# A change to a kernel

A Trainium2 kernel in Tile for eight cores. Each change is traced through the code before it is run; then its result is given, and at the end why.

## The inputs

From the reference program:

~~~python
D_MODEL = 2048
BATCH = 1
SEQ = 512
DEPTH = 1
CHUNK = 64
Q_BLOCK = 128
SB_HEAD_DIM = 64
SB_WIDTH = D_MODEL // 2
SB_HEADS = SB_WIDTH // SB_HEAD_DIM
CONV_GROUP_DIM = 64
CONV_WIDTH = D_MODEL // 4
CONV_GROUPS = CONV_WIDTH // CONV_GROUP_DIM
CONV_KERNEL = 31
SG_HEAD_DIM = 128
SG_WIDTH = D_MODEL // 4
SG_HEADS = SG_WIDTH // SG_HEAD_DIM
SG_CHUNK = 128
D_MIX = SB_WIDTH + CONV_WIDTH + SG_WIDTH
D_IN_PROJ = 3 * SB_WIDTH + 2 * CONV_WIDTH + 2 * SG_WIDTH
D_FF = ((8 * D_MODEL // 3 + 255) // 256) * 256
FFN_CONV_KERNEL = 3
EPS = 1e-6
kernel_name = 'hybrid_sb_conformer_sgmlp_block'
_first_inputs = setup_float32
_narrow_inputs = setup_float32
~~~

The reference program's inputs, by name, type and shape, before any split over the cores:

~~~text
x: bfloat16 [1, 512, 2048]
mix_norm: bfloat16 [1, 2048]
w_in: bfloat16 [1, 2048, 5120]
conv_w: bfloat16 [1, 31, 512]
conv_b: bfloat16 [1, 512]
conv_ln_g: bfloat16 [1, 512]
conv_ln_b: bfloat16 [1, 512]
sg_v_norm: bfloat16 [1, 512]
sg_w: bfloat16 [1, 4, 128, 128]
sg_b: bfloat16 [1, 4, 128]
merge_norm: bfloat16 [1, 2048]
w_out: bfloat16 [1, 2048, 2048]
ffn_norm: bfloat16 [1, 2048]
w_gate: bfloat16 [1, 2048, 5632]
w_up: bfloat16 [1, 2048, 5632]
ffn_conv_w: bfloat16 [1, 3, 5632]
ffn_conv_b: bfloat16 [1, 5632]
w_down: bfloat16 [1, 5632, 2048]
final_norm: bfloat16 [2048]
~~~

## The kernel

This version passes the check below. Parts that the changes do not touch are left out, as marked.

~~~python
from concourse import mybir
import concourse.bass as bass
from contextlib import ExitStack
BF = mybir.dt.bfloat16
F32 = mybir.dt.float32
F32R = mybir.dt.float32r
ACT = mybir.ActivationFunctionType
ALU = mybir.AluOpType
AX = mybir.AxisListType
ET = mybir.EngineType
EPS = 1e-6
KT = 16
CH = 256
PAD = 16
def input_shard_spec():
    a = ("core_a", "core_b", "hbm")
    return {
        "w_gate": (None, None, a),
        "w_up": (None, None, a),
        "w_down": (None, a, None),
        "w_out": (None, None, a),
        "ffn_norm": (None, a),
# ... lines 23 to 29 left out
class Merge:
    LAT = 0.17
    def __init__(self, banks=8):
        self.free = {}
        self.events = {}
        self.chains = []
        self.banks = banks
    def add(self, prio, gen):
        self.chains.append([prio, len(self.chains), gen, 0.0, None, None, None])
# ... lines 39 to 57 left out
        live = [c for c in self.chains if self._advance(c)]
# ... lines 59 to 98 left out
def kernel(tc, ins, outs):
    nc = tc.nc
    out = outs[0]
    V, S, T, G, SY = nc.vector, nc.scalar, nc.tensor, nc.gpsimd, nc.sync
    groups = [list(range(8))]
    S.preload_act_table_set("natural_log_exp_and_others")
    pid = nc.partition_id()
    head = pid // 2
    par = pid % 2
    with tc.sbuf_pool(name="cst", bufs=1) as cp, tc.sbuf_pool(name="wts", bufs=1) as wp, \
# ... lines 109 to 111 left out
        sa = stg.enter_context(tc.sbuf_pool(name="sa", bufs=1))
        late.enter_context(tc.manual_schedule(engines={ET.PE, ET.Activation, ET.DVE, ET.Pool, ET.SP}))
        def ps(name, dt=F32, n=512):
            return pp.tile([128, n], dt, name=name, tag="ps")
        x_in, w_in = ins["x"], ins["w_in"]
        xr = [sa.tile([128, 2048], BF, name=f"xrow{t}") for t in range(2)]
        xrow = xr * 2
        stg0 = sa.tile([16, 128], BF, name="stg0")
        stg1 = sa.tile([36, 64], BF, name="stg1")
        stg2 = sa.tile([4, 128], BF, name="stg2")
        stg3 = sa.tile([24, 128], BF, name="stg3")
        gv = cp.tile([128, 128], BF, name="gv")
        sgb = cp.tile([128, 128], BF, name="sgb")
        sgw = sa.tile([128, 128], BF, name="sgw")
        fg8 = sa.tile([8, 256], BF, name="fg8")
        r_cw, r_cb, r_lg, r_lb, r_mc, NR = 1, 0, 32, 33, 34, 35
        r_fn, r_ms, r_mg = 0, 2, 3
        G.memset(stg3[:], 0.0)
        def ld(out_, in_):
            SY.dma_start(out=out_, in_=in_)
        def ld_x(t):
            ld(xrow[t][:], x_in[0, 128 * t:128 * t + 128, :])
        def new_w(name):
            return sa.tile([128, KT, 128], BF, name=name)
        def ld_w(w, o, c, n):
            ld(w[:, :, o:o + n], w_in[0, :, bass.ds(c, n)].rearrange("(k p) c -> p k c", p=128))
        w_cv, w_q, w_k, w_u, w_v, w_vv = (new_w(f"w{i}") for i in range(6))
        fcw, fcb = ins["ffn_conv_w"], ins["ffn_conv_b"]
        ld_x(0)
        ld(stg0[:], ins["mix_norm"][0].rearrange("(k p) -> k p", p=128))
        ld(stg1[r_cw:r_cw + 31, :], ins["conv_w"][0])
        ld_x(1)
# ... lines 144 to 152 left out
        ld_w(w_k, 0, pid * 128 + 1024, 128)
        ld(stg2[r_fn:r_fn + 2, :], ins["ffn_norm"][0].rearrange("(k p) -> k p", p=128))
        ld(sgw[:], ins["sg_w"][0, bass.ds(head, 1), :, :].rearrange("o i j -> (o i) j"))
        ld_w(w_u, 0, head * 128 + 4096, 128)
        ld(gv[:], ins["sg_v_norm"][0:1, bass.ds(head * 128, 128)].to_broadcast([128, 128]))
        ld(sgb[:], ins["sg_b"][0, bass.ds(head, 1), :].to_broadcast([128, 128]))
        ld_w(w_v, 0, head * 128 + 4608, 128)
        recent = []
        def bulk(out_, in_):
            d = SY.dma_start(out=out_, in_=in_)
            if len(recent) >= 3:
                tc.add_manual_dep(d.ins, recent[-3].ins.name,
                                  mybir.DependencyInfo(mybir.DependencyClass.Sync, mybir.DependencyReason.DATA),
                                  reason="bound the bulk loads in flight")
            recent.append(d)
        xo = ap.tile([128, 4, 256], BF, name="xo")
        wo_a = wp.tile([128, 8, 256], BF, name="wo_a")
        wo_b = wp.tile([128, 4, 256], BF, name="wo_b")
        wo_c = wp.tile([128, 4, 256], BF, name="wo_c")
        wo = ins["w_out"]
        wg = [wp.tile([128, KT, n], BF, name=f"wg{i}") for i, n in enumerate((384, 320))]
        wu = [wp.tile([128, KT, n], BF, name=f"wu{i}") for i, n in enumerate((384, 320))]
        def loads():
            yield ("ev", "xp01", "xp11", "sq0", "sq1")
            ld_x(2)
            ld_w(w_vv, 0, pid * 128 + 2048, 128)
            for k in range(3):
                ld(stg3[5 * k:5 * k + 5, :], fcw[0, k, 0:640].rearrange("(j p) -> j p", p=128))
            ld_x(3)
            ld(stg3[15:18, 0:64], fcw[0, :, 640:704])
            ld(stg3[18:23, :], fcb[0, 0:640].rearrange("(j p) -> j p", p=128))
            bulk(xo[:], x_in[0, :, bass.ds(pid * 256, 256)].rearrange("(t p) c -> p t c", p=128))
            ld(stg3[23:24, 0:64], fcb[0:1, 640:704])
            ld(fg8[:], ins["final_norm"].rearrange("(b c) -> b c", c=256))
            bulk(wo_b[:], wo[0, 1024:1536, :].rearrange("(p f) c -> p f c", f=4))
            bulk(wo_c[:], wo[0, 1536:2048, :].rearrange("(k p) c -> p k c", p=128))
            bulk(wo_a[:], wo[0, 0:1024, :].rearrange("(k p) c -> p k c", p=128))
            for i, (c0, n) in enumerate(((0, 384), (384, 320))):
                for w, nm in ((wg, "w_gate"), (wu, "w_up")):
                    for q in range(4):
                        bulk(w[i][:, 4 * q:4 * q + 4, :],
                             ins[nm][0, 512 * q:512 * q + 512, c0:c0 + n].rearrange("(k p) c -> p k c", p=128))
            yield ("set", "loads")
        ident = cp.tile([128, 128], BF, name="ident")
        G.memset(ident[:], 1.0)
        G.affine_select(out=ident[:], in_=ident[:], pattern=[[-1, 128]], compare_op=ALU.is_equal, fill=0.0, base=0, channel_multiplier=1)
        identf = cp.tile([128, 128], F32, name="identf")
        neg = cp.tile([128, 128], BF, name="neg")
        G.memset(neg[:], 0.0)
        G.affine_select(out=neg[:], in_=neg[:], pattern=[[1, 128]], compare_op=ALU.is_gt, fill=-1e38, base=0, channel_multiplier=-1)
        trif = sa.tile([128, 128], F32, name="trif")
        G.memset(trif[:], -1.0)
        G.affine_select(out=trif[:], in_=trif[:], pattern=[[-1, 128]], compare_op=ALU.is_ge, fill=0.0, base=0, channel_multiplier=1)
        tri = cp.tile([128, 128], F32R, name="tri")
        negonef = sa.tile([128, 128], F32, name="negonef")
        G.memset(negonef[:], -1.0)
        negone = cp.tile([128, 128], F32R, name="negone")
        ones = cp.tile([128, 128], BF, name="ones")
        G.memset(ones[:], 1.0)
        j128 = cp.tile([128, 128], BF, name="j128")
        G.memset(j128[:], 1.0 / 128)
        bm = cp.tile([128, 128], BF, name="bm")
# ... lines 215 to 217 left out
        cbm = sa.tile([128, 128], F32, name="cbm")
        cmat = sa.tile([128, 64], F32, name="cmat")
        m8 = cp.tile([128, 128], F32, name="m8")
        G.memset(m8[:], 1.0)
        G.affine_select(out=m8[:], in_=m8[:], pattern=[[-8, 16], [0, 8]], compare_op=ALU.is_ge, fill=0.0, base=0, channel_multiplier=1)
        G.affine_select(out=m8[:], in_=m8[:], pattern=[[8, 16], [0, 8]], compare_op=ALU.is_ge, fill=0.0, base=7, channel_multiplier=-1)
        epsc = cp.tile([128, 1], F32, name="epsc")
        G.memset(epsc[:], EPS)
        zeroc = cp.tile([128, 1], F32, name="zeroc")
        G.memset(zeroc[:], 0.0)
        sel8 = cp.tile([8, 128], BF, name="sel8")
        G.memset(sel8[:], 1.0)
        G.affine_select(out=sel8[:], in_=sel8[:], pattern=[[0, 16], [1, 8]], compare_op=ALU.is_equal, fill=0.0, base=0, channel_multiplier=-1)
        sel16 = cp.tile([8, 128], BF, name="sel16")
        G.memset(sel16[:], 1.0)
        G.affine_select(out=sel16[:], in_=sel16[:], pattern=[[1, 8], [0, 16]], compare_op=ALU.is_equal, fill=0.0, base=0, channel_multiplier=-1)
        m16 = cp.tile([128, 8, 16], F32, name="m16")
        own = cp.tile([128, 8], F32, name="own")
        gT = cp.tile([128, 16], F32, name="gT")
        cc_ = cp.tile([128, 28], F32, name="cc_")
        rsc = [cp.tile([128, 2], F32, name=f"rsc{c}") for c in range(2)]
        rsu = [ap.tile([128, 128], F32, name=f"rsu{c}") for c in range(2)]
        sq4 = cp.tile([128, 8], F32, name="sq4")
        rsel = [cp.tile([128, 1], F32, name=f"rsel{c}") for c in range(2)]
        rsb = [ap.tile([128, CH], F32, name=f"rsb{c}") for c in range(2)]
        dC0 = ap.tile([128, 8, 516], BF, name="dC0")
        cv_ = cp.tile([128, 36], F32, name="cv_")
        coef = cp.tile([128, 32], F32, name="coef")
        toep = cp.tile([128, 32, 64], BF, name="toep")
        bcen = cp.tile([128, 1], F32, name="bcen")
        sgwT = cp.tile([128, 128], BF, name="sgwT")
        fg = cp.tile([128, 256], F32, name="fg")
        fg2 = cp.tile([128, 256], F32, name="fg2")
        hT = [sa.tile([128, KT, CH], BF, name=f"hT{c}") for c in range(2)]
        qT = [ap.tile([128, CH], BF, name=f"qT{c}") for c in range(2)]
        kT = [ap.tile([128, CH], BF, name=f"kT{c}") for c in range(2)]
        vv = [ap.tile([128, 2, 128], BF, name=f"vv{c}") for c in range(2)]
        ht = ap.tile([128, PAD + 256], BF, name="ht")
        G.memset(ht[:, 0:PAD], 0.0)
        pS = [ap.tile([128, CH], BF, name=f"pS{c}") for c in range(2)]
        pG = [ap.tile([128, 128], BF, name=f"pG{c}") for c in range(2)]
        pB = [ap.tile([64, CH], BF, name=f"pB{c}") for c in range(2)]
        dS = [ap.tile([128, 8, CH], BF, name=f"dS{c}") for c in range(2)]
        dG = [ap.tile([128, 8, 128], BF, name=f"dG{c}") for c in range(2)]
        dB = [ap.tile([128, 4, CH], BF, name=f"dB{c}") for c in range(2)]
        halo = [ap.tile([128, 6, 2], F32, name=f"halo{c}") for c in range(3)]
# ... lines 264 to 267 left out
        def open_cc(n, dests):
            nonlocal cc, sems
            if cstack[0] is not None:
                cstack[0].close()
            cstack[0] = ExitStack()
            cc = cstack[0].enter_context(tc.collective(replica_groups=groups, sems=n, shared_outs=dests))
            sems = list(cc.sems)
        def send(out_, src, **kw):
            s = sems.pop(0)
            inc = cc.remote_dma_broadcast_einops(out_, src, remote_sem=s, **kw)
            cc.wait_inc(s, inc, acquire=[out_])
        def rsqrt_(out_, in_, tmp, scale=1.0):
            S.activation(tmp, in_, ACT.Ln, bias=epsc[0:in_.shape[0]], scale=scale)
            S.activation(out_, tmp, ACT.Exp, scale=-0.5)
        def cpy(e, out_, in_, scale=None):
            if e == "A":
                S.activation(out_, in_, ACT.Copy, scale=1.0 if scale is None else scale)
            elif scale is None:
                V.tensor_copy(out_, in_)
            else:
                V.tensor_scalar(out_, in_, scale, None, ALU.mult)
        def mf(n):
            return n / 1950.0
        def mm(n):
            return n / 2400.0
        def col(r):
            return cc_[:, r:r + 1]
# ... lines 295 to 384 left out
        def rows(t, at):
            c = t // 2
            if t > 1:
                yield ("ev", "loads", f"sq{t - 1}")
            yield ("at", at)
            sq = sa.tile([128, 2048], BF, name="sq", tag="sq")
            if c == 0:
                yield ("A", 1.9)
                S.activation(sq[:], xrow[t][:], ACT.Square, accum_out=rsc[c][:, t % 2:t % 2 + 1])
            else:
                for i in range(4):
                    yield ("A", 0.55)
                    S.activation(sq[:, 512 * i:512 * i + 512], xrow[t][:, 512 * i:512 * i + 512], ACT.Square,
                                 accum_out=sq4[:, 4 * (t % 2) + i:4 * (t % 2) + i + 1])
                yield ("D", 0.1)
                V.tensor_reduce(rsc[c][:, t % 2:t % 2 + 1], sq4[:, 4 * (t % 2):4 * (t % 2) + 4], AX.X, ALU.add)
            yield ("set", f"sq{t}")
        def rsum(c):
            yield ("ev", f"sq{2 * c}", f"sq{2 * c + 1}")
            yield ("A", 0.4)
            rsqrt_(rsc[c][:], rsc[c][:], rsc[c][:], 1.0 / 2048)
            yield ("set", f"rsc{c}")
            yield ("D", 0.4)
            dg = tp.tile([128, CH], F32R, name="dg", tag="t1", bufs=4)
            for t in range(2):
                V.tensor_scalar(dg[:, 128 * t:128 * t + 128], identf[:], rsc[c][:, t:t + 1], -1.0, ALU.mult, ALU.mult)
            V.tensor_copy(rsel[c][:], rsc[c][:, bass.ds(par, 1)])
            yield ("P", 0.45, 1)
            p = ps("rsp")
            T.matmul(p[:, 0:CH], lhsT=negone[:], rhs=dg[:], start=True, stop=True)
            yield ("D", 0.36)
            V.tensor_copy(rsb[c][:], p[:, 0:CH])
            V.tensor_copy(rsu[c][:], rsb[c][:, bass.ds(par * 128, 128)])
            yield ("free", 1)
            yield ("set", f"rsb{c}")
        def xpose(t, at):
            c, cs = t // 2, slice(128 * (t % 2), 128 * (t % 2) + 128)
            yield ("ev", "gT", *(["loads"] if t > 1 else []))
            yield ("at", at)
            ks = []
            for b in range(2):
                yield ("P", 8 * mm(128) * (2 if c == 0 else 1), 1)
                p = ps("xps", BF, 1024)
                for kk in range(8):
                    T.transpose(p[:, kk * 128:kk * 128 + 128], xrow[t][:, (8 * b + kk) * 128:(8 * b + kk) * 128 + 128], ident[:])
                yield ("set", f"xp{t}{b}")
                ks.append(p)
            for b, o in ((0, 0), (0, 4), (1, 0), (1, 4)):
                p = ks[b]
                e = yield ("X", 1.04, 0.62)
                if e == "D":
                    V.tensor_tensor(hT[c][:, 8 * b + o:8 * b + o + 4, cs], p[:, 128 * o:128 * (o + 4)].rearrange("p (k t) -> p k t", k=4),
                                    gT[:, 8 * b + o:8 * b + o + 4].unsqueeze(2).to_broadcast([128, 4, 128]), ALU.mult)
                else:
                    for kk in range(o, o + 4):
                        S.activation(hT[c][:, 8 * b + kk, cs], p[:, kk * 128:kk * 128 + 128],
                                     ACT.Copy, scale=gT[:, 8 * b + kk:8 * b + kk + 1])
                if o:
                    yield ("free", 1)
                else:
                    yield ("lat", -0.9)
            yield ("lat", 0.2)
            yield ("set", f"hT{t}")
        def xsel(c):
            yield ("ev", f"hT{2 * c}", f"hT{2 * c + 1}")
            yield ("D", 0.6)
            xs = sa.tile([128, KT, 128], BF, name="xs", tag="xs")
            xs_t[c] = xs
            V.tensor_copy(xs[:], hT[c][:, :, bass.ds(par * 128, 128)])
            yield ("set", f"xs{c}")
        xs_t = {}
        def acc(p, w, lhs, rhs, n, first=True):
            for k4 in range(0, KT, 4):
                yield ("P", 4 * mm(n)) if k4 else ("P", 4 * mm(n), 1 if first else 0)
                if k4 == 0 and first:
                    p.append(ps(w))
                for k in range(k4, k4 + 4):
                    T.matmul(p[0][:, 0:n] if first else p[0][:, 128:128 + n],
                             lhsT=lhs(k), rhs=rhs(k), start=k == 0, stop=k == KT - 1)
        def proj(c, w, name):
            p = []
            yield from acc(p, name, lambda k: w[:, k, :], lambda k: hT[c][:, k, :], CH)
            return p[0]
        def qkv(c, at):
            yield ("ev", f"hT{2 * c}", f"hT{2 * c + 1}")
            yield ("at", at)
            p = yield from proj(c, w_q, "qps")
            yield ("set", f"pq{c}")
            yield ("ev", f"rsb{c}")
            yield ("D", 0.42)
            V.scalar_tensor_tensor(qT[c][:], p[:, 0:CH], 0.125, rsb[c][:], ALU.mult, ALU.mult)
            yield ("free", 1)
            yield ("set", f"q{c}")
        def kproj(c, at):
            yield ("ev", f"hT{2 * c}", f"hT{2 * c + 1}")
            yield ("at", at)
            p = yield from proj(c, w_k, "kps")
            yield ("set", f"pk{c}")
            yield ("ev", f"rsb{c}")
            yield ("D", 0.36)
            V.tensor_tensor(kT[c][:], p[:, 0:CH], rsb[c][:], ALU.mult)
            yield ("free", 1)
            yield ("set", f"k{c}")
        def vproj(c, at):
            yield ("ev", f"hT{2 * c}", f"hT{2 * c + 1}")
            yield ("ev", "loads")
            yield ("at", at)
            p = []
            yield from acc(p, "vvps", lambda k: hT[c][:, k, 0:128], lambda k: w_vv[:, k, :], 128)
            yield from acc(p, "", lambda k: hT[c][:, k, 128:256], lambda k: w_vv[:, k, :], 128, False)
            yield ("set", f"pv{c}")
            for t in range(2):
                e = yield ("X", 0.26, 0.22)
                cpy(e, vv[c][:, t, :], p[0][:, 128 * t:128 * t + 128], rsc[c][:, t:t + 1])
            yield ("free", 1)
            yield ("set", f"v{c}")
        def att_head(c, h, st):
# ... lines 502 to 523 left out
            for b, blk in enumerate(banks):
                o = tot[b]
                yield ("D", 0.12 + o / 960)
                e1 = tp.tile([128, 512], F32, name="e1", tag="e1", bufs=6)
# ... lines 528 to 535 left out
            for b, blk in enumerate(banks):
                o = tot[b]
                yield ("D", 0.12 + o / 960)
                spt = tp.tile([128, 512], F32R, name="spt", tag="e1", bufs=6)
# ... lines 540 to 554 left out
            for b, blk in enumerate(banks):
                o = tot[b]
                yield ("A", 0.16 + o / 1400)
                w_ = tp.tile([128, 512], BF, name="w_", tag="w_", bufs=4)
# ... lines 559 to 572 left out
        def att_tail(c, st):
            yield ("ev", f"av{c}0", f"av{c}1", "cc")
            ops = st["ops"]
            yield ("A", 0.36)
            sq = tp.tile([128, CH], BF, name="asq", tag="sqb", bufs=3)
            S.activation(sq[:], ops[:, 0:CH], ACT.Square)
            yield ("P", mm(CH) + 0.1, 1)
            mps = ps("mps")
            T.matmul(mps[:, 0:CH], lhsT=bm[:], rhs=sq[:], start=True, stop=True)
            rs = tp.tile([128, CH], F32, name="ars", tag="t1", bufs=4)
            yield ("A", 0.75)
            rsqrt_(rs[:], mps[:, 0:CH], rs[:])
            yield ("D", 0.42)
            V.scalar_tensor_tensor(pS[c][:], ops[:, 0:CH], col(r_ms), rs[:], ALU.mult, ALU.mult)
            yield ("free", 2)
            yield ("set", f"pS{c}")
        def conv(c, at):
            yield ("ev", f"hT{2 * c}", f"hT{2 * c + 1}")
# ... lines 591 to 593 left out
            yield ("ev", f"rsb{c}")
            yield ("D", 0.56)
            e = tp.tile([64, CH], F32, name="ce", tag="t1", bufs=4)
            V.tensor_tensor(e[:], p[64:128, 0:CH], rsb[c][64:128, :], ALU.mult)
            V.tensor_scalar(e[:], e[:], -40.0, None, ALU.max)
# ... lines 599 to 603 left out
            V.tensor_tensor(e[:], e[:], rsb[c][0:64, :], ALU.mult)
# ... lines 605 to 617 left out
            sq = tp.tile([128, 128], BF, name="csq", tag="csq")
# ... lines 619 to 623 left out
            rs = tp.tile([128, 128], F32, name="crs", tag="crs")
# ... lines 625 to 627 left out
            yn = tp.tile([128, 128], F32, name="cyn", tag="cyn")
            V.scalar_tensor_tensor(yn[:], y[:, 0:128], bcen[:], rs[:], ALU.add, ALU.mult)
            V.tensor_scalar(yn[:], yn[:], cv_[:, r_lg:r_lg + 1], cv_[:, r_lb:r_lb + 1], ALU.mult, ALU.add)
            e2 = tp.tile([128, 128], F32, name="ce2", tag="ce2")
# ... lines 632 to 640 left out
            sq2 = tp.tile([128, 128], BF, name="csq2", tag="csq")
# ... lines 642 to 646 left out
            rs2 = tp.tile([128, 128], F32, name="crs2", tag="crs")
# ... lines 648 to 654 left out
        def sgu(c, at):
            yield ("ev", f"hT{2 * c}", f"hT{2 * c + 1}")
# ... lines 657 to 664 left out
            yield ("ev", f"rsb{c}")
            x = tp.tile([128, CH], F32, name="gx", tag="t1", bufs=4)
            g = tp.tile([128, CH], F32, name="gg", tag="gg", bufs=1)
            e = tp.tile([128, CH], F32, name="ge", tag="t1", bufs=4)
            yield ("D", 0.6)
            V.tensor_tensor(x[:, 0:128], p[:, 0:128], rsu[c][:], ALU.mult)
            V.tensor_scalar(x[:, 128:256], p[:, 128:256], rsel[c][:, 0:1], None, ALU.mult)
            yield ("free", 1)
            yield ("A", 0.36)
            S.activation(g[:], x[:], ACT.Square)
            yield ("D", 0.75)
            V.tensor_scalar(g[:], g[:], 0.044715, 1.0, ALU.mult, ALU.add)
            V.tensor_tensor(g[:], g[:], x[:], ALU.mult)
# ... lines 678 to 683 left out
            V.tensor_tensor(g[:], e[:], x[:], ALU.mult)
            yield ("A", 0.7)
            sq = tp.tile([128, 128], BF, name="gsq", tag="gsq")
            ss = tp.tile([128, 2], F32, name="gss", tag="gss")
# ... lines 688 to 690 left out
            vn = tp.tile([128, 128], BF, name="vn", tag="vn")
# ... lines 692 to 697 left out
            y = tp.tile([128, 128], F32, name="gy", tag="gy")
# ... lines 699 to 702 left out
            sq2 = tp.tile([128, 128], BF, name="gsq2", tag="gsq")
# ... lines 704 to 708 left out
            rs = tp.tile([128, 128], F32, name="grs", tag="crs")
# ... lines 710 to 715 left out
        late_t = {"dC": [dC0], "pC": [ap.tile([128, 516], BF, name=f"pC{c}") for c in range(2)],
                  "x1t": [ap.tile([128, 256], F32, name=f"x1t{t}") for t in range(4)],
                  "rs2b": rsb}
        def switch():
            yield ("ev", "pq1", "pk1", "pv1", "pc1", "pu1", "loads")
            stg.close()
            sb = late.enter_context(tc.sbuf_pool(name="sb", bufs=1, reuse_waits="tile"))
            L = late_t
            L["act"] = [sb.tile([128, 6, CH], BF, name=f"act{c}") for c in range(2)]
            L["dR"] = [sb.tile([128, 8, 256], BF, name=f"dR{t}")[:] for t in range(2)] + [d[:] for d in dS]
            L["dO"] = [sb.tile([128, 8, 256], BF, name=f"dO{t}")[:] for t in range(2)]
            L["dO"] += [dC0[:, :, 256 * t:256 * t + 256] for t in range(2)]
            L["dC"].append(sb.tile([128, 8, 516], BF, name="dC1"))
            L["wgu"] = sb.tile([128, KT, 128], BF, name="wgu")
            L["pt"] = [sb.tile([128, 2048], BF, name=f"pt{t}") for t in range(2)] * 2
            L["wd"] = [sb.tile([128, 2048], BF, name=f"wd{j}") for j in range(6)]
            G.memset(L["wd"][5][64:128, :], 0.0)
            for c in range(2):
                G.memset(L["act"][c][64:128, 5, :], 0.0)
            for j in range(6):
                n = 128 if j < 5 else 64
                bulk(L["wd"][j][0:n, :], ins["w_down"][0, 128 * j:128 * j + n, :])
            yield ("set", "sb")
        def comm():
            open_cc(7, [d[:] for d in dB + dG + dS + [dC0]])
            yield ("set", "cc1")
            yield ("ev", "sb", *[f"tx_{k}{c}" for k in ("conv", "sg", "pS") for c in range(2)], "tx_pC0")
            open_cc(1, [late_t["dC"][1][:]])
            yield ("set", "cc2")
            yield ("ev", "tx_pC1", "up05", "wo11")
            open_cc(8, [dC0[:]] + late_t["dR"] + late_t["dO"][:2])
            yield ("set", "cc3")
        def sender(k, kind, c):
            yield ("ev", f"cc{k}", f"{kind}{c}")
            yield ("G", 0.1)
            tx(kind, c)
            yield ("set", f"tx_{kind}{c}")
        def tx(kind, c):
            if kind == "conv":
                send(dB[c][:], pB[c][:], repeat="R (a b) t -> S (R a) b t", sizes={"b": 4})
            elif kind == "sg":
                send(dG[c][:], pG[c][:], repeat="R p f -> S p R f")
            elif kind == "pS":
                send(dS[c][:], pS[c][:], repeat="R p f -> S p R f")
            elif kind == "pC":
                send(late_t["dC"][c][:], late_t["pC"][c][:], repeat="R p f -> S p R f")
            elif kind == "pt3":
                if c == 0:
                    shared.append(sems.pop(0))
                shared.append(cc.remote_dma_broadcast_einops(
                    late_t["dR"][3][32 * c:32 * c + 32, :, :],
                    late_t["pt"][3][:, 512 * c:512 * c + 512].rearrange("p (b c) -> p b c", c=256),
                    remote_sem=shared[0], rearrange="R (S t) b c -> S (b t) R c", sizes={"b": 2}))
                if c == 3:
                    cc.wait_inc(shared[0], sum(shared[1:]), acquire=[late_t["dR"][3]])
            elif kind == "po" and c == 3:
                send(late_t["dO"][c], po_t[c][:], repeat="R (b t) c -> S (t b) R c", sizes={"b": 8})
            elif kind == "pt":
                send(late_t["dR"][c], late_t["pt"][c][:].rearrange("p (b c) -> p b c", c=256),
                     rearrange="R (S t) b c -> S (t b) R c")
            else:
                send(late_t["dO"][c], po_t[c][:], repeat="R p c -> S p R c")
        x1f_t, po_t, fps, shared = {}, {}, {}, []
        def wout(c):
            L = late_t
# ... lines 781 to 807 left out
            for m in range(2):
                yield ("A", 0.36)
                sq = tp.tile([128, CH], BF, name="wsq", tag="sqb", bufs=3)
# ... lines 811 to 821 left out
            V.tensor_copy(L["pC"][c][:, 512:514], sp[:, 0:2])
            V.tensor_tensor(L["pC"][c][:, 514:516], sp[:, 0:2], L["pC"][c][:, 512:514], ALU.subtract)
            yield ("free", 1)
            yield ("set", f"pC{c}")
            for m in range(2):
                e = yield ("X", 0.36, 0.36)
                f = tp.tile([128, CH], F32, name="x1f", tag="t1", bufs=4)
# ... lines 829 to 840 left out
        def scale(c):
            L = late_t
            yield ("ev", f"tx_pC{c}")
            yield ("lat", 4.8)
            ss = tp.tile([128, 2], F32, name="fss", tag="fss")
# ... lines 846 to 850 left out
            dg = tp.tile([128, CH], F32R, name="dg", tag="t1", bufs=4)
# ... lines 852 to 854 left out
            p = ps("rsp")
            T.matmul(p[:, 0:CH], lhsT=negone[:], rhs=dg[:], start=True, stop=True)
            yield ("D", 0.36)
            V.tensor_copy(L["rs2b"][c][:], p[:, 0:CH])
            yield ("free", 1)
            yield ("set", f"rs2b{c}")
        def wslice(w, j):
            return w[j // 3], 128 * (j % 3)
        def wgu():
            yield ("ev", "sb")
            yield ("at", 58.0)
            for o, w in ((0, wg), (64, wu)):
                yield ("D", 0.6)
                V.tensor_copy(late_t["wgu"][:, :, o:o + 64], w[1][:, :, 256:320])
            yield ("set", "wgu")
        def up_pe(c):
            L = late_t
            yield ("ev", f"tx_pC{c}")
            yield ("lat", 4.6)
            def hk(k):
                return L["dC"][c][:, k // 2, 256 * (k % 2):256 * (k % 2) + 256]
# ... lines 876 to 893 left out
        def up_post(c):
            L = late_t
            yield ("ev", f"rs2b{c}", "cf", "sb")
            for j in range(6):
# ... lines 898 to 904 left out
                gs = tp.tile([128, 2 + CH], F32, name="gs", tag="gs", bufs=3)
# ... lines 906 to 910 left out
                cv = tp.tile([128, CH], F32, name="cv", tag="cv", bufs=2)
# ... lines 912 to 916 left out
                u = tp.tile([128, CH], F32, name="fu", tag="fu", bufs=2)
# ... lines 918 to 935 left out
        def down(t):
            L = late_t
# ... lines 938 to 955 left out
        def down_post(t):
            L = late_t
# ... lines 958 to 976 left out
        def final(t):
            L = late_t
            yield ("ev", f"tx_pt{t}" if t < 3 else "tx_pt33")
            yield ("lat", 3.5 if t < 3 else 2.6)
            if t < 3:
                p = tp.tile([128, 256], F32, name="rsum", tag="fu", bufs=2)
                for i in range(0, 256, 64):
                    yield ("D", 0.6)
                    V.tensor_reduce(p[:, i:i + 64], L["dR"][t][:, :, i:i + 64].rearrange("p r c -> p c r"), AX.X, ALU.add)
# ... lines 986 to 991 left out
            sq = tp.tile([128, 256], BF, name="osq", tag="sqb", bufs=3)
            ss = tp.tile([128, 2], F32, name="oss", tag="oss")
# ... lines 994 to 1000 left out
            po = tp.tile([128, 256], BF, name="po", tag="po")
# ... lines 1002 to 1013 left out
        mg = Merge()
        mg.add(0, prep())
        for t in range(4):
            mg.add(4 + 10 * (t // 2), rows(t, (4.0, 5.6, 22.4, 26.8)[t]))
            mg.add(2 + 10 * (t // 2), xpose(t, (4.2, 5.9, 22.8, 27.2)[t]))
        for c in range(2):
            st = {}
            pr = 3 + 10 * c
            mg.add(pr - 1, rsum(c))
            mg.add(pr - 1, xsel(c))
            mg.add(pr, conv(c, 9.4))
            mg.add(pr, qkv(c, 12.3))
            mg.add(pr, kproj(c, 15.2))
            mg.add(pr, sgu(c, 21.0))
            mg.add(pr, vproj(c, 25.5))
# ... lines 1029 to 1032 left out
        for k, kind, cs in ((1, "conv", (0, 1)), (1, "sg", (0, 1)), (1, "pS", (0, 1)), (1, "pC", (0,)), (2, "pC", (1,)),
# ... lines 1034 to 1053 left out
~~~

## The check

Each version is built for the chip and then run in the instruction-level simulator with its race detector on. The run must end, and the outputs must be finite and agree with the reference within bounds. A version can fail by a data race, a semaphore race, a deadlock, NaN or inf, wrong values, a read of memory that it has not written, or a refusal by the build. The simulator fills memory that was never written with NaN and refuses most reads of bytes that still belong to an earlier tile. Tile gives a tile its slot at its first write; tiles of one tag take their slots in the order in which the code first writes them, while other ready work may be reordered; a deadlock over slots is found when the kernel is built. The race detector takes semaphore waits and drains, with what follows from them, as order. Queue order serves between TensorE's matmuls and transposes, except in the row-tile case below; on another engine it does not order a compute instruction's write after an earlier compute instruction's read, whatever the distance. It also counts as data races, when nothing orders them, two engines on one PSUM bank and 32-partition quadrant, reads included; two matmuls from different row tiles of one tiling mode into one bank and quadrant; and two Pool instructions in which different Q7 cores both read or both write the same 16 partitions, the cores being counted from each operand's start partition. A wait on an engine's compute instruction covers its earlier compute instructions. Most reads of SBUF or PSUM bytes last written under another tensor's name are refused, padding included.

## Change 1, to the kernel above

~~~diff
--- before.py
+++ after.py
@@ -114,8 +114,7 @@
         def ps(name, dt=F32, n=512):
             return pp.tile([128, n], dt, name=name, tag="ps")
         x_in, w_in = ins["x"], ins["w_in"]
-        xr = [sa.tile([128, 2048], BF, name=f"xrow{t}") for t in range(2)]
-        xrow = xr * 2
+        xown = sa.tile([128, 1024], BF, name="xown")
         stg0 = sa.tile([16, 128], BF, name="stg0")
         stg1 = sa.tile([36, 64], BF, name="stg1")
         stg2 = sa.tile([4, 128], BF, name="stg2")
@@ -128,19 +127,17 @@
         r_fn, r_ms, r_mg = 0, 2, 3
         G.memset(stg3[:], 0.0)
         def ld(out_, in_):
-            SY.dma_start(out=out_, in_=in_)
-        def ld_x(t):
-            ld(xrow[t][:], x_in[0, 128 * t:128 * t + 128, :])
+            return SY.dma_start(out=out_, in_=in_)
         def new_w(name):
             return sa.tile([128, KT, 128], BF, name=name)
         def ld_w(w, o, c, n):
-            ld(w[:, :, o:o + n], w_in[0, :, bass.ds(c, n)].rearrange("(k p) c -> p k c", p=128))
+            return ld(w[:, :, o:o + n], w_in[0, :, bass.ds(c, n)].rearrange("(k p) c -> p k c", p=128))
         w_cv, w_q, w_k, w_u, w_v, w_vv = (new_w(f"w{i}") for i in range(6))
         fcw, fcb = ins["ffn_conv_w"], ins["ffn_conv_b"]
-        ld_x(0)
         ld(stg0[:], ins["mix_norm"][0].rearrange("(k p) -> k p", p=128))
+        for c in range(2):
+            ld(xown[64 * c:64 * c + 64, :], x_in[0, bass.ds(pid * 32 + 256 * c, 32), :].rearrange("t (h c) -> (t h) c", h=2))
         ld(stg1[r_cw:r_cw + 31, :], ins["conv_w"][0])
-        ld_x(1)
         ld(stg1[r_cb:r_cb + 1, :], ins["conv_b"][0:1, :])
         ld(stg1[r_lg:r_lg + 1, :], ins["conv_ln_g"][0:1, :])
         ld_w(w_cv, 0, pid * 64 + 3072, 64)
@@ -150,13 +147,6 @@
         ld_w(w_q, 0, pid * 128, 128)
         ld(stg2[r_ms:r_ms + 1, :], ins["merge_norm"][0:1, bass.ds(pid * 128, 128)])
         ld(stg2[r_mg:r_mg + 1, :], ins["merge_norm"][0:1, bass.ds(head * 128 + 1536, 128)])
-        ld_w(w_k, 0, pid * 128 + 1024, 128)
-        ld(stg2[r_fn:r_fn + 2, :], ins["ffn_norm"][0].rearrange("(k p) -> k p", p=128))
-        ld(sgw[:], ins["sg_w"][0, bass.ds(head, 1), :, :].rearrange("o i j -> (o i) j"))
-        ld_w(w_u, 0, head * 128 + 4096, 128)
-        ld(gv[:], ins["sg_v_norm"][0:1, bass.ds(head * 128, 128)].to_broadcast([128, 128]))
-        ld(sgb[:], ins["sg_b"][0, bass.ds(head, 1), :].to_broadcast([128, 128]))
-        ld_w(w_v, 0, head * 128 + 4608, 128)
         recent = []
         def bulk(out_, in_):
             d = SY.dma_start(out=out_, in_=in_)
@@ -173,12 +163,20 @@
         wg = [wp.tile([128, KT, n], BF, name=f"wg{i}") for i, n in enumerate((384, 320))]
         wu = [wp.tile([128, KT, n], BF, name=f"wu{i}") for i, n in enumerate((384, 320))]
         def loads():
-            yield ("ev", "xp01", "xp11", "sq0", "sq1")
-            ld_x(2)
+            yield ("ev", "hs1")
+            d = ld_w(w_k, 0, pid * 128 + 1024, 128)
+            tc.add_manual_dep(d.ins, hsent[-1].ins.name,
+                              mybir.DependencyInfo(mybir.DependencyClass.Sync, mybir.DependencyReason.DATA),
+                              reason="the exchange of h goes first")
+            ld(stg2[r_fn:r_fn + 2, :], ins["ffn_norm"][0].rearrange("(k p) -> k p", p=128))
+            ld(sgw[:], ins["sg_w"][0, bass.ds(head, 1), :, :].rearrange("o i j -> (o i) j"))
+            ld_w(w_u, 0, head * 128 + 4096, 128)
+            ld(gv[:], ins["sg_v_norm"][0:1, bass.ds(head * 128, 128)].to_broadcast([128, 128]))
+            ld(sgb[:], ins["sg_b"][0, bass.ds(head, 1), :].to_broadcast([128, 128]))
+            ld_w(w_v, 0, head * 128 + 4608, 128)
             ld_w(w_vv, 0, pid * 128 + 2048, 128)
             for k in range(3):
                 ld(stg3[5 * k:5 * k + 5, :], fcw[0, k, 0:640].rearrange("(j p) -> j p", p=128))
-            ld_x(3)
             ld(stg3[15:18, 0:64], fcw[0, :, 640:704])
             ld(stg3[18:23, :], fcb[0, 0:640].rearrange("(j p) -> j p", p=128))
             bulk(xo[:], x_in[0, :, bass.ds(pid * 256, 256)].rearrange("(t p) c -> p t c", p=128))
@@ -197,6 +195,10 @@
         G.memset(ident[:], 1.0)
         G.affine_select(out=ident[:], in_=ident[:], pattern=[[-1, 128]], compare_op=ALU.is_equal, fill=0.0, base=0, channel_multiplier=1)
         identf = cp.tile([128, 128], F32, name="identf")
+        m2c = sa.tile([128, 128], F32, name="m2c")
+        G.memset(m2c[:], 1.0)
+        G.affine_select(out=m2c[:], in_=m2c[:], pattern=[[-2, 64], [0, 2]], compare_op=ALU.is_ge, fill=0.0, base=0, channel_multiplier=1)
+        G.affine_select(out=m2c[:], in_=m2c[:], pattern=[[2, 64], [0, 2]], compare_op=ALU.is_ge, fill=0.0, base=1, channel_multiplier=-1)
         neg = cp.tile([128, 128], BF, name="neg")
         G.memset(neg[:], 0.0)
         G.affine_select(out=neg[:], in_=neg[:], pattern=[[1, 128]], compare_op=ALU.is_gt, fill=-1e38, base=0, channel_multiplier=-1)
@@ -235,11 +237,10 @@
         own = cp.tile([128, 8], F32, name="own")
         gT = cp.tile([128, 16], F32, name="gT")
         cc_ = cp.tile([128, 28], F32, name="cc_")
-        rsc = [cp.tile([128, 2], F32, name=f"rsc{c}") for c in range(2)]
-        rsu = [ap.tile([128, 128], F32, name=f"rsu{c}") for c in range(2)]
-        sq4 = cp.tile([128, 8], F32, name="sq4")
-        rsel = [cp.tile([128, 1], F32, name=f"rsel{c}") for c in range(2)]
-        rsb = [ap.tile([128, CH], F32, name=f"rsb{c}") for c in range(2)]
+        rsx = cp.tile([128, 2], F32, name="rsx")
+        rs2b = [ap.tile([128, CH], F32, name=f"rs2b{c}") for c in range(2)]
+        hs = [sa.tile([128, 512], BF, name=f"hs{c}") for c in range(2)]
+        hsent = []
         dC0 = ap.tile([128, 8, 516], BF, name="dC0")
         cv_ = cp.tile([128, 36], F32, name="cv_")
         coef = cp.tile([128, 32], F32, name="coef")
@@ -248,7 +249,8 @@
         sgwT = cp.tile([128, 128], BF, name="sgwT")
         fg = cp.tile([128, 256], F32, name="fg")
         fg2 = cp.tile([128, 256], F32, name="fg2")
-        hT = [sa.tile([128, KT, CH], BF, name=f"hT{c}") for c in range(2)]
+        hTs = [ap.tile([128, 8, 512], BF, name=f"hT{c}") for c in range(2)]
+        hT = [h[:].rearrange("p r (k t) -> p r k t", k=KT) for h in hTs]
         qT = [ap.tile([128, CH], BF, name=f"qT{c}") for c in range(2)]
         kT = [ap.tile([128, CH], BF, name=f"kT{c}") for c in range(2)]
         vv = [ap.tile([128, 2, 128], BF, name=f"vv{c}") for c in range(2)]
@@ -382,75 +384,40 @@
                 yield ("D", 0.15)
                 V.tensor_scalar(dB[b // 4][:, b % 4, :], late_t["x1t"][3][:], own[:, b:b + 1], None, ALU.mult)
             yield ("set", "x1full")
-        def rows(t, at):
-            c = t // 2
-            if t > 1:
-                yield ("ev", "loads", f"sq{t - 1}")
-            yield ("at", at)
-            sq = sa.tile([128, 2048], BF, name="sq", tag="sq")
-            if c == 0:
-                yield ("A", 1.9)
-                S.activation(sq[:], xrow[t][:], ACT.Square, accum_out=rsc[c][:, t % 2:t % 2 + 1])
-            else:
-                for i in range(4):
-                    yield ("A", 0.55)
-                    S.activation(sq[:, 512 * i:512 * i + 512], xrow[t][:, 512 * i:512 * i + 512], ACT.Square,
-                                 accum_out=sq4[:, 4 * (t % 2) + i:4 * (t % 2) + i + 1])
-                yield ("D", 0.1)
-                V.tensor_reduce(rsc[c][:, t % 2:t % 2 + 1], sq4[:, 4 * (t % 2):4 * (t % 2) + 4], AX.X, ALU.add)
-            yield ("set", f"sq{t}")
-        def rsum(c):
-            yield ("ev", f"sq{2 * c}", f"sq{2 * c + 1}")
+        def xnorm():
+            yield ("at", 3.5)
+            yield ("A", 1.0)
+            xn = sa.tile([128, 1024], BF, name="xn")
+            S.activation(xn[:], xown[:], ACT.Square, accum_out=rsx[:, 0:1])
+            yield ("P", 0.1, 1)
+            p = ps("xsp")
+            T.matmul(p[:, 0:1], lhsT=m2c[:], rhs=rsx[:, 0:1], start=True, stop=True)
             yield ("A", 0.4)
-            rsqrt_(rsc[c][:], rsc[c][:], rsc[c][:], 1.0 / 2048)
-            yield ("set", f"rsc{c}")
-            yield ("D", 0.4)
-            dg = tp.tile([128, CH], F32R, name="dg", tag="t1", bufs=4)
-            for t in range(2):
-                V.tensor_scalar(dg[:, 128 * t:128 * t + 128], identf[:], rsc[c][:, t:t + 1], -1.0, ALU.mult, ALU.mult)
-            V.tensor_copy(rsel[c][:], rsc[c][:, bass.ds(par, 1)])
-            yield ("P", 0.45, 1)
-            p = ps("rsp")
-            T.matmul(p[:, 0:CH], lhsT=negone[:], rhs=dg[:], start=True, stop=True)
-            yield ("D", 0.36)
-            V.tensor_copy(rsb[c][:], p[:, 0:CH])
-            V.tensor_copy(rsu[c][:], rsb[c][:, bass.ds(par * 128, 128)])
-            yield ("free", 1)
-            yield ("set", f"rsb{c}")
-        def xpose(t, at):
-            c, cs = t // 2, slice(128 * (t % 2), 128 * (t % 2) + 128)
-            yield ("ev", "gT", *(["loads"] if t > 1 else []))
-            yield ("at", at)
-            ks = []
-            for b in range(2):
-                yield ("P", 8 * mm(128) * (2 if c == 0 else 1), 1)
-                p = ps("xps", BF, 1024)
-                for kk in range(8):
-                    T.transpose(p[:, kk * 128:kk * 128 + 128], xrow[t][:, (8 * b + kk) * 128:(8 * b + kk) * 128 + 128], ident[:])
-                yield ("set", f"xp{t}{b}")
-                ks.append(p)
-            for b, o in ((0, 0), (0, 4), (1, 0), (1, 4)):
-                p = ks[b]
-                e = yield ("X", 1.04, 0.62)
-                if e == "D":
-                    V.tensor_tensor(hT[c][:, 8 * b + o:8 * b + o + 4, cs], p[:, 128 * o:128 * (o + 4)].rearrange("p (k t) -> p k t", k=4),
-                                    gT[:, 8 * b + o:8 * b + o + 4].unsqueeze(2).to_broadcast([128, 4, 128]), ALU.mult)
-                else:
-                    for kk in range(o, o + 4):
-                        S.activation(hT[c][:, 8 * b + kk, cs], p[:, kk * 128:kk * 128 + 128],
-                                     ACT.Copy, scale=gT[:, 8 * b + kk:8 * b + kk + 1])
-                if o:
-                    yield ("free", 1)
-                else:
-                    yield ("lat", -0.9)
-            yield ("lat", 0.2)
-            yield ("set", f"hT{t}")
-        def xsel(c):
-            yield ("ev", f"hT{2 * c}", f"hT{2 * c + 1}")
+            rsqrt_(rsx[:, 1:2], p[:, 0:1], rsx[:, 0:1], 1.0 / 2048)
+            yield ("free", 1)
+            yield ("D", 0.6)
+            V.tensor_scalar(xn[:], xown[:], rsx[:, 1:2], None, ALU.mult)
+            yield ("ev", "gT")
+            yield ("P", 1.0, 1)
+            p = ps("xps", BF, 1024)
+            for j in range(8):
+                T.transpose(p[:, 128 * j:128 * j + 128], xn[:, 128 * j:128 * j + 128], ident[:])
+            pv = p[:].rearrange("p (j c t h) -> p j c t h", j=8, c=2, h=2)
+            for c in range(2):
+                for h in range(2):
+                    yield ("D", 0.38)
+                    hsent.append(V.tensor_tensor(hs[c][:, 256 * h:256 * h + 256].rearrange("p (j t) -> p j t", j=8), pv[:, :, c, :, h],
+                                                 gT[:, 8 * h:8 * h + 8].unsqueeze(2).to_broadcast([128, 8, 32]), ALU.mult))
+                yield ("set", f"hs{c}")
+            yield ("free", 1)
+        def harrive(c):
+            yield ("ev", f"tx_hs{c}")
+            yield ("at", (12.4, 15.7)[c])
+            yield ("set", f"hT{c}")
             yield ("D", 0.6)
             xs = sa.tile([128, KT, 128], BF, name="xs", tag="xs")
             xs_t[c] = xs
-            V.tensor_copy(xs[:], hT[c][:, :, bass.ds(par * 128, 128)])
+            V.tensor_copy(xs[:].rearrange("p k (r t) -> p r k t", r=4), hT[c][:, bass.ds(par * 4, 4), :, :])
             yield ("set", f"xs{c}")
         xs_t = {}
         def acc(p, w, lhs, rhs, n, first=True):
@@ -463,39 +430,42 @@
                              lhsT=lhs(k), rhs=rhs(k), start=k == 0, stop=k == KT - 1)
         def proj(c, w, name):
             p = []
-            yield from acc(p, name, lambda k: w[:, k, :], lambda k: hT[c][:, k, :], CH)
+            yield from acc(p, name, lambda k: w[:, k, :], lambda k: hT[c][:, :, k, :], CH)
             return p[0]
         def qkv(c, at):
-            yield ("ev", f"hT{2 * c}", f"hT{2 * c + 1}")
+            yield ("ev", f"hT{c}")
             yield ("at", at)
             p = yield from proj(c, w_q, "qps")
             yield ("set", f"pq{c}")
-            yield ("ev", f"rsb{c}")
-            yield ("D", 0.42)
-            V.scalar_tensor_tensor(qT[c][:], p[:, 0:CH], 0.125, rsb[c][:], ALU.mult, ALU.mult)
+            e = yield ("X", 0.36, 0.36)
+            cpy(e, qT[c][:], p[:, 0:CH], 0.125)
             yield ("free", 1)
             yield ("set", f"q{c}")
         def kproj(c, at):
-            yield ("ev", f"hT{2 * c}", f"hT{2 * c + 1}")
+            yield ("ev", f"hT{c}")
             yield ("at", at)
             p = yield from proj(c, w_k, "kps")
             yield ("set", f"pk{c}")
-            yield ("ev", f"rsb{c}")
-            yield ("D", 0.36)
-            V.tensor_tensor(kT[c][:], p[:, 0:CH], rsb[c][:], ALU.mult)
+            e = yield ("X", 0.36, 0.36)
+            cpy(e, kT[c][:], p[:, 0:CH])
             yield ("free", 1)
             yield ("set", f"k{c}")
         def vproj(c, at):
-            yield ("ev", f"hT{2 * c}", f"hT{2 * c + 1}")
+            yield ("ev", f"hT{c}")
             yield ("ev", "loads")
             yield ("at", at)
-            p = []
-            yield from acc(p, "vvps", lambda k: hT[c][:, k, 0:128], lambda k: w_vv[:, k, :], 128)
-            yield from acc(p, "", lambda k: hT[c][:, k, 128:256], lambda k: w_vv[:, k, :], 128, False)
+            p = yield from proj(c, w_vv, "vvps")
             yield ("set", f"pv{c}")
+            e = yield ("X", 0.36, 0.36)
+            vT = tp.tile([128, CH], BF, name="vT", tag="sqb", bufs=3)
+            cpy(e, vT[:], p[:, 0:CH])
+            yield ("free", 1)
+            yield ("P", 0.2, 1)
+            p = ps("vtps", BF, 1024)
             for t in range(2):
-                e = yield ("X", 0.26, 0.22)
-                cpy(e, vv[c][:, t, :], p[0][:, 128 * t:128 * t + 128], rsc[c][:, t:t + 1])
+                T.transpose(p[:, 128 * t:128 * t + 128], vT[:, 128 * t:128 * t + 128], ident[:])
+            e = yield ("X", 0.36, 0.36)
+            cpy(e, vv[c][:].rearrange("p t d -> p (t d)"), p[:, 0:256])
             yield ("free", 1)
             yield ("set", f"v{c}")
         def att_head(c, h, st):
@@ -587,21 +557,18 @@
             yield ("free", 2)
             yield ("set", f"pS{c}")
         def conv(c, at):
-            yield ("ev", f"hT{2 * c}", f"hT{2 * c + 1}")
+            yield ("ev", f"hT{c}")
             yield ("at", at)
             p = yield from proj(c, w_cv, "cps")
             yield ("set", f"pc{c}")
-            yield ("ev", f"rsb{c}")
-            yield ("D", 0.56)
+            yield ("D", 0.36)
             e = tp.tile([64, CH], F32, name="ce", tag="t1", bufs=4)
-            V.tensor_tensor(e[:], p[64:128, 0:CH], rsb[c][64:128, :], ALU.mult)
-            V.tensor_scalar(e[:], e[:], -40.0, None, ALU.max)
+            V.tensor_scalar(e[:], p[64:128, 0:CH], -40.0, None, ALU.max)
             yield ("A", 1.0)
             S.activation(e[:], e[:], ACT.Exp, scale=-1.0)
             S.activation(e[:], e[:], ACT.Ln, bias=1.0)
             S.activation(e[:], e[:], ACT.Exp, scale=-1.0)
             yield ("D", 0.6)
-            V.tensor_tensor(e[:], e[:], rsb[c][0:64, :], ALU.mult)
             for o in range(2):
                 V.tensor_tensor(ht[64 * o:64 * o + 64, PAD + 128 * c:PAD + 128 * c + 128],
                                 p[0:64, o:CH:2], e[:, o::2], ALU.mult)
@@ -653,7 +620,7 @@
             yield ("free", 1)
             yield ("set", f"conv{c}")
         def sgu(c, at):
-            yield ("ev", f"hT{2 * c}", f"hT{2 * c + 1}")
+            yield ("ev", f"hT{c}")
             yield ("at", at)
             yield ("ev", f"xs{c}")
             xs = xs_t[c]
@@ -662,26 +629,22 @@
             yield from acc(p, "", lambda k: xs[:, k, :], lambda k: w_v[:, k, :], 128, False)
             p = p[0]
             yield ("set", f"pu{c}")
-            yield ("ev", f"rsb{c}")
-            x = tp.tile([128, CH], F32, name="gx", tag="t1", bufs=4)
-            g = tp.tile([128, CH], F32, name="gg", tag="gg", bufs=1)
+            x = p[:, 0:CH]
+            g = tp.tile([128, CH], F32, name="gg", tag="gg", bufs=2)
             e = tp.tile([128, CH], F32, name="ge", tag="t1", bufs=4)
-            yield ("D", 0.6)
-            V.tensor_tensor(x[:, 0:128], p[:, 0:128], rsu[c][:], ALU.mult)
-            V.tensor_scalar(x[:, 128:256], p[:, 128:256], rsel[c][:, 0:1], None, ALU.mult)
-            yield ("free", 1)
             yield ("A", 0.36)
-            S.activation(g[:], x[:], ACT.Square)
+            S.activation(g[:], x, ACT.Square)
             yield ("D", 0.75)
             V.tensor_scalar(g[:], g[:], 0.044715, 1.0, ALU.mult, ALU.add)
-            V.tensor_tensor(g[:], g[:], x[:], ALU.mult)
+            V.tensor_tensor(g[:], g[:], x, ALU.mult)
             V.tensor_scalar(g[:], g[:], -25.0, None, ALU.max)
             yield ("A", 1.0)
             S.activation(e[:], g[:], ACT.Exp, scale=-1.5957691216057308)
             S.activation(e[:], e[:], ACT.Ln, bias=1.0)
             S.activation(e[:], e[:], ACT.Exp, scale=-1.0)
             yield ("D", 0.34)
-            V.tensor_tensor(g[:], e[:], x[:], ALU.mult)
+            V.tensor_tensor(g[:], e[:], x, ALU.mult)
+            yield ("free", 1)
             yield ("A", 0.7)
             sq = tp.tile([128, 128], BF, name="gsq", tag="gsq")
             ss = tp.tile([128, 2], F32, name="gss", tag="gss")
@@ -715,15 +678,15 @@
             yield ("set", f"sg{c}")
         late_t = {"dC": [dC0], "pC": [ap.tile([128, 516], BF, name=f"pC{c}") for c in range(2)],
                   "x1t": [ap.tile([128, 256], F32, name=f"x1t{t}") for t in range(4)],
-                  "rs2b": rsb}
+                  "rs2b": rs2b}
         def switch():
             yield ("ev", "pq1", "pk1", "pv1", "pc1", "pu1", "loads")
             stg.close()
             sb = late.enter_context(tc.sbuf_pool(name="sb", bufs=1, reuse_waits="tile"))
             L = late_t
             L["act"] = [sb.tile([128, 6, CH], BF, name=f"act{c}") for c in range(2)]
-            L["dR"] = [sb.tile([128, 8, 256], BF, name=f"dR{t}")[:] for t in range(2)] + [d[:] for d in dS]
-            L["dO"] = [sb.tile([128, 8, 256], BF, name=f"dO{t}")[:] for t in range(2)]
+            L["dR"] = [hTs[0][:, :, 256 * t:256 * t + 256] for t in range(2)] + [d[:] for d in dS]
+            L["dO"] = [hTs[1][:, :, 256 * t:256 * t + 256] for t in range(2)]
             L["dO"] += [dC0[:, :, 256 * t:256 * t + 256] for t in range(2)]
             L["dC"].append(sb.tile([128, 8, 516], BF, name="dC1"))
             L["wgu"] = sb.tile([128, KT, 128], BF, name="wgu")
@@ -737,13 +700,13 @@
                 bulk(L["wd"][j][0:n, :], ins["w_down"][0, 128 * j:128 * j + n, :])
             yield ("set", "sb")
         def comm():
-            open_cc(7, [d[:] for d in dB + dG + dS + [dC0]])
+            open_cc(9, [d[:] for d in hTs + dB + dG + dS + [dC0]])
             yield ("set", "cc1")
-            yield ("ev", "sb", *[f"tx_{k}{c}" for k in ("conv", "sg", "pS") for c in range(2)], "tx_pC0")
+            yield ("ev", "sb", *[f"tx_{k}{c}" for k in ("hs", "conv", "sg", "pS") for c in range(2)], "tx_pC0")
             open_cc(1, [late_t["dC"][1][:]])
             yield ("set", "cc2")
             yield ("ev", "tx_pC1", "up05", "wo11")
-            open_cc(8, [dC0[:]] + late_t["dR"] + late_t["dO"][:2])
+            open_cc(8, [dC0[:]] + [d[:] for d in hTs + dS])
             yield ("set", "cc3")
         def sender(k, kind, c):
             yield ("ev", f"cc{k}", f"{kind}{c}")
@@ -751,7 +714,9 @@
             tx(kind, c)
             yield ("set", f"tx_{kind}{c}")
         def tx(kind, c):
-            if kind == "conv":
+            if kind == "hs":
+                send(hTs[c][:], hs[c][:], repeat="R p f -> S p R f")
+            elif kind == "conv":
                 send(dB[c][:], pB[c][:], repeat="R (a b) t -> S (R a) b t", sizes={"b": 4})
             elif kind == "sg":
                 send(dG[c][:], pG[c][:], repeat="R p f -> S p R f")
@@ -1013,24 +978,21 @@
             yield ("set", f"st{t}")
         mg = Merge()
         mg.add(0, prep())
-        for t in range(4):
-            mg.add(4 + 10 * (t // 2), rows(t, (4.0, 5.6, 22.4, 26.8)[t]))
-            mg.add(2 + 10 * (t // 2), xpose(t, (4.2, 5.9, 22.8, 27.2)[t]))
+        mg.add(0, xnorm())
         for c in range(2):
             st = {}
             pr = 3 + 10 * c
-            mg.add(pr - 1, rsum(c))
-            mg.add(pr - 1, xsel(c))
+            mg.add(pr - 1, harrive(c))
             mg.add(pr, conv(c, 9.4))
             mg.add(pr, qkv(c, 12.3))
-            mg.add(pr, kproj(c, 15.2))
-            mg.add(pr, sgu(c, 21.0))
-            mg.add(pr, vproj(c, 25.5))
+            mg.add(pr, kproj(c, 17.8))
+            mg.add(pr, sgu(c, 23.8))
+            mg.add(pr, vproj(c, 26.8))
             for h in range(2):
                 mg.add(pr, att_head(c, h, st))
             mg.add(pr, att_tail(c, st))
         mg.add(0, comm())
-        for k, kind, cs in ((1, "conv", (0, 1)), (1, "sg", (0, 1)), (1, "pS", (0, 1)), (1, "pC", (0,)), (2, "pC", (1,)),
+        for k, kind, cs in ((1, "hs", (0, 1)), (1, "conv", (0, 1)), (1, "sg", (0, 1)), (1, "pS", (0, 1)), (1, "pC", (0,)), (2, "pC", (1,)),
                             (3, "pt", (0, 1, 2)), (3, "pt3", range(4)), (3, "po", range(4))):
             for c in cs:
                 mg.add(0, sender(k, kind, c))
~~~

### Trace

1. The hunks in order.
 - Tiles `xr`/`xrow` go; `xown` [128,1024] BF enters `sa`.
 - `ld` and `ld_w` return the DMA; `ld_x` goes; two `xown` loads replace it.
 - The loads of `w_k`, `stg2[r_fn]`, `sgw`, `w_u`, `gv`, `sgb`, `w_v` move into `loads()`, behind `hs1` and a manual dependency.
 - `m2c` [128,128] F32 is built on Pool.
 - `rsc`, `rsu`, `sq4`, `rsel`, `rsb` go; `rsx`, `rs2b`, `hs` (two of 512 BF) and `hsent` enter.
 - `hT` becomes a view of `hTs` [128,8,512] in `ap`.
 - `rows`, `rsum`, `xpose`, `xsel` become `xnorm` and `harrive`.
 - `qkv`, `kproj`, `vproj`, `conv`, `sgu` drop the `rsb` factor; `vproj` transposes through a `vtps` bank and a `vT` tile of tag `sqb`; `sgu` keeps its PSUM bank longer and gives `gg` two slots.
 - `dR[0:2]` and `dO[0:2]` become halves of `hTs`; `open_cc(7` becomes 9; a `hs` send is added.
 - The start times change: `harrive` (12.4, 15.7), `kproj` 17.8, `sgu` 23.8, `vproj` 26.8.

2. Is `xown` laid out as the sum and transposes expect? Partition is 64c + 2t + h, with t in 0..31. `m2c` keeps p − 2i ≥ 0 and 2i + 1 − p ≥ 0, so column pairs 2i, 2i+1 see rows 2i and 2i+1. For row 0 the sum covers partitions 0 and 1; for row 127 it covers 126 and 127. Both halves of a token are added and scaled by 1/2048, as before.

3. Is the transposed view right? Eight transposes fill 8 × 128 BF = 2048 bytes, one bank. In `pv`, column 128j + 64c + 2t + h holds feature 1024h + 128j + p, so k = 8h + j. The write goes to `256 * h` plus 32j + t, hence 32k + t, and `gT[:, 8 * h:8 * h + 8]` is the matching gain. For h = 1, j = 7 the last offset is 256 + 224 + 31 = 511. VectorE reads one PSUM tensor here, which the page on PSUM in the Trainium skill allows.

4. Does the broadcast rebuild the chunk? Core R sends tokens 32R..32R+31 of each chunk to row R of `hTs[c]`; `hT[c][:, :, k, :]` has 8 × 32 = 256 columns in token order. `bass.ds(par * 4, 4)` takes 128 tokens, and `"p k (r t) -> p r k t"` gives 4 × 16 × 32 on both sides. The operand has three free dims, so it stays in a four-dim pattern.

5. Semaphore count: hs 2, conv 2, sg 2, pS 2, pC0 1 make 9, equal to `open_cc(9`. The third group still has pt 3, pt3 1, po 4, which is 8. Each later `open_cc` waits for the sends of the earlier group, now including `tx_hs`.

6. Can a remote `pt` land in `hTs[0]` while a projection still reads it? `cc3` opens after `up05` and `cc2`; `cc2` waits on `sb`, and `sb` on `pq1`, `pk1`, `pv1`, `pc1`, `pu1`. Chunk 0 readers precede the chunk 0 `pC` send listed there. The `shared_outs` list names both `hTs`, so the collective knows these tiles.

7. Space: `ap` gains 16384 bytes for `hTs` and loses 1024 for `rsu`; `gg` adds 1024. `sb` loses 4 × 4096 = 16384. `sa` loses 8192 + 16384 + 4096 and gains 2048 + 512 + 2048 + 2048. Neither phase grows to any amount that matters.

8. Moved loads: `kproj` reads `w_k` without `loads`. `loads()` has no inner yield, so all its DMAs are issued once `hs1` is set, about 0.8 after `hs0`; `kproj` is held to 17.8. When `prep` reads `stg2` and `sgw` is left out, and no finding rests on it.

9. Removed waits: the old `xsel(1)` waited for `hT2` and `hT3`, whose transposes were held to 22.8 and 27.2 and needed `loads`. That placed the write of the second `xs` after the chunk 0 `sgu`, held to 21.0. The new `harrive(1)` waits only for `tx_hs1` and 15.7. The new start of chunk 0 `sgu` is 23.8.

10. How many slots has `xs`? `xs = sa.tile([128, KT, 128], BF, name="xs", tag="xs")` in pool `sa`, `bufs=1`: one slot of 4096 bytes. First trip, c = 0: the copy is issued around 12.4 and fills the slot. Second trip, c = 1: the copy is issued around 15.7, needing the same slot. The readers of the first `xs` are the `acc` matmuls of `sgu(0)`, `lambda k: xs[:, k, :]`, issued at 23.8 or later. So the second first-write stands on VectorE ahead of readers that have not been issued.

11. Does reordering rescue it? `tc.manual_schedule(engines={ET.PE, ET.Activation, ET.DVE, ET.Pool, ET.SP})` fixes each engine's order as written, and the Trainium skill gives VectorE a strict FIFO. VectorE stops at the second copy until the `sgu(0)` matmuls finish. On TensorE, work issued between 15.7 and 23.8 stands ahead of them: `kproj(0)`, the first steps of the attention of chunk 0, `conv(1)`, later steps of `conv(0)`. `conv(1)` starts from `hT1`, and its VectorE step `V.tensor_scalar(e[:], p[64:128, 0:CH], ...)` comes behind the stalled copy; banks of tag `ps` are likewise freed by VectorE. TensorE then waits on VectorE and VectorE on TensorE.

12. Could the copy be held past 23.8 by priority? It is in a chain of priority 12 asking 0.6 of VectorE, and the window is 8 long with several pauses in the chunk 0 work. The chooser `run` is partly left out, so this is likely rather than proven. The printed `harrive` has no event tying c = 1 to `pu0`.

13. Remaining places: `sgu` keeps `x` in PSUM and frees it after its last read, `V.tensor_tensor(g[:], e[:], x, ALU.mult)`. `vT` lives briefly in three `sqb` slots; its two transposes write 512 bytes of one bank. `gg` was given a second slot for the closer chunks, whereas `xs` was not.

14. Weighing: layout, counts and space hold up. The one-slot `xs` with its second write issued before the first one's readers should close a cycle between VectorE and TensorE. The forecast is that the build reports a deadlock over slots.

Verdict before the run: it deadlocks (chance of passing: 17 in 100).

### Result

The version deadlocked.

~~~text
concourse.bass_interp.DeadlockException: Deadlock detected!
Tile xs_410 (needed by I-411, InstTensorCopy from kernel.py::420) is waiting for a slot of tag 'xs' (without tag= or offset=, a tile's tag is its name) of pool 'sa' (bufs=1); all of that tag's slots are held by xs_356.
If the tiles on a line above must be live at the same time, raise bufs= for their tag or give some of them another tag.
Core 0, ins I-423, InstTensorCopy from kernel.py::343 deadlocked waiting for instruction I-411, InstTensorCopy from kernel.py::420 to start in instruction I-423
Core 0, ins I-424, InstMemset from kernel.py::344 deadlocked waiting for instruction I-423, InstTensorCopy from kernel.py::343 to complete in instruction I-424
Core 0, ins I-442, InstTensorCopy from kernel.py::351 deadlocked waiting for instruction I-424, InstMemset from kernel.py::344 to start in instruction I-442
Core 0, ins I-457, InstTensorScalarPtr from kernel.py::596 deadlocked waiting for instruction I-442, InstTensorCopy from kernel.py::351 to start in instruction I-457
Core 0, ins I-458, InstTensorScalarPtr from kernel.py::597 deadlocked waiting for instruction I-457, InstTensorScalarPtr from kernel.py::596 to complete in instruction I-458
Core 0, ins I-460, InstTensorScalarPtr from kernel.py::599 deadlocked waiting for instruction I-458, InstTensorScalarPtr from kernel.py::597 to complete in instruction I-460
Core 0, ins I-474, InstActivation from kernel.py::602 deadlocked waiting for instruction I-460, InstTensorScalarPtr from kernel.py::599 to complete in instruction I-474
Core 0, ins I-475, InstActivation from kernel.py::603 deadlocked waiting for instruction I-474, InstActivation from kernel.py::602 to complete in instruction I-475
Core 0, ins I-476, InstActivation from kernel.py::604 deadlocked waiting for instruction I-475, InstActivation from kernel.py::603 to complete in instruction I-476
Core 0, ins I-483, InstTensorScalarPtr from kernel.py::498 de
~~~

## Trying a fix

Step 10 found it: `xs_356` is chunk 0's `xs`, `xs_410` chunk 1's, and I-411 the second `harrive` copy, held by `bufs=1` in pool `sa`. Both must be live, so tag `xs` needs two slots. The message is cut at I-483.

~~~diff
--- before.py
+++ after.py
@@ -416,5 +416,5 @@
             yield ("set", f"hT{c}")
             yield ("D", 0.6)
-            xs = sa.tile([128, KT, 128], BF, name="xs", tag="xs")
+            xs = sa.tile([128, KT, 128], BF, name="xs", tag="xs", bufs=2)
             xs_t[c] = xs
             V.tensor_copy(xs[:].rearrange("p k (r t) -> p r k t", r=4), hT[c][:, bass.ds(par * 4, 4), :, :])
~~~

Only two `xs` tiles are made, so with two slots neither copy waits for a slot. Pool `sa` grows by 4096 bytes per partition, within the 22016 that the change took off it net; `ap` grew by 16384, so the sum still falls. The risk is a fault hidden so far: another tag now shared by closer chunks, or `prep` reading a moved load in lines left out. Chance of passing: 66 in 100.

The patched version passed the check.

The run confirms that a second slot of tag `xs` removes the deadlock in the check; the patched version was not run on a chip. The patch cures the fault, adds no order and gives up 4096 bytes per partition. "Both must be live" is too strong: waiting for `pu0` before the second copy should mend it too. "`ap` grew by 16384" omits `rsu`: the net is 15360, and the sum still falls.

## Why change 1 failed

The deciding rule is in the check: tiles of one tag are first written in the order in which the code writes them, and `tc.manual_schedule` keeps each engine's written order. A second first-write that waits for the first tile's only slot holds up all that is written behind it on its engine, and this deadlocks when the first tile's readers need any of that work. Before the change, `xsel(1)` waited on `hT2` and `hT3`, whose transposes waited for `loads` and were held to 22.8 and 27.2, later than `sgu(0)`'s 21.0.

On a chip. The build stops while the instructions are being ordered, so no program exists and nothing reaches a chip.

The trace in hindsight. The trace's forecast was right. Steps 9 to 11 decided it: 15.7 against 23.8, one slot, readers not yet issued, fixed engine order.

Step 7's numbers hold: two `rsu` tiles of 128 F32 are 1024 bytes, and its sums for `ap`, `sb` and `sa` agree with the diff, the added `gg` slot being in `tp`. Step 8's "no inner yield" holds too: `loads()` yields `ev` first and `set` last, and none lies between its DMAs. Step 1 is loose in saying that all five chains drop the `rsb` factor: `vproj` dropped `rsc`, and `sgu` dropped `rsu` and `rsel`. No later step rests on it.

Step 12 rested on the partly omitted `run`; the result settles that doubt, since the copy was placed too early. Step 11's return path through TensorE stays likely. Step 8 left `prep`'s reads open; the pass of the patched version settles them for the check.

To carry over. When a change under a manual schedule removes waits or moves start times, check for each tag that has fewer slots than tiles that no reader of the tile to be replaced needs work written behind the next tile's first write on that write's engine. Where one does, move the write behind those readers or give the tag another slot.
